# A change to a kernel

A Trainium2 kernel in Tile. Each change is traced through the code before it is run; then its result is given, and at the end why.

## The inputs

From the reference program:

~~~python
D_MODEL = 1024
BATCH = 1
SEQ = 512
DEPTH = 1
GRID_W = 64
CTX_LEN = 256
ATTN_HEADS = 8
ATTN_KV_HEADS = 2
ATTN_GROUP = ATTN_HEADS // ATTN_KV_HEADS
ATTN_HEAD_DIM = 64
WINDOW = 128
ATTN_BLOCK = 128
ROPE_BASE = 10000.0
DN_HEADS = 4
DN_HEAD_DIM = 128
DN_CONV = 5
DN_CHUNK = 64
ATTN_Q_W = ATTN_HEADS * ATTN_HEAD_DIM
ATTN_KV_W = ATTN_KV_HEADS * ATTN_HEAD_DIM
DN_W = DN_HEADS * DN_HEAD_DIM
MIX_W = ATTN_Q_W + DN_W
D_IN = ATTN_Q_W + 2 * ATTN_KV_W + 4 * DN_W + 4 * DN_HEADS
IN_SPLITS = (ATTN_Q_W, ATTN_Q_W + ATTN_KV_W, ATTN_Q_W + 2 * ATTN_KV_W,
             ATTN_Q_W + 2 * ATTN_KV_W + 3 * DN_W, ATTN_Q_W + 2 * ATTN_KV_W + 4 * DN_W)
PEER_HEADS = 8
PEER_N_KEYS = 128
PEER_EXPERTS = PEER_N_KEYS ** 2
PEER_KEY_HALF = 128
PEER_TOPK = 16
PEER_BLOCK = 128
DEEPNORM_ALPHA = (2 * DEPTH) ** 0.25
DEEPNORM_BETA = (8 * DEPTH) ** -0.25
LN_EPS = 1e-6
NEG_INF = -1e30
kernel_name = "hybrid_swa_gdn_peer_dit_layer"
_drawn_inputs = setup_inputs
def setup_inputs(seed: int = 0) -> dict:
    key = jax.random.key(seed)
    ks = jax.random.split(key, 22)
    d = D_MODEL
    def nrm(k, shape, s):
        return jax.random.normal(k, shape, jnp.float32) * s
    dt = jnp.exp(jax.random.uniform(ks[9], (DEPTH, 2, DN_HEADS), jnp.float32,
                                    minval=math.log(1e-3), maxval=math.log(1e-1)))
    return {
        "x": nrm(ks[0], (BATCH, SEQ, d), 1.0),
        "c": nrm(ks[1], (BATCH, d), 1.0),
        "ctx": nrm(ks[2], (BATCH, CTX_LEN, d), 1.0),
        "c_ctx": nrm(ks[3], (d,), 1.0),
        "w_ada": nrm(ks[4], (DEPTH, d, 6 * d), d ** -0.5),
        "b_ada": nrm(ks[5], (DEPTH, 6 * d), 0.02),
        "w_in": nrm(ks[6], (DEPTH, d, D_IN), d ** -0.5),
        "conv_w": nrm(ks[7], (DEPTH, DN_CONV, 3 * DN_W), DN_CONV ** -0.5),
        "a_log": jnp.log(jax.random.uniform(ks[8], (DEPTH, 2, DN_HEADS), jnp.float32,
                                            minval=1.0, maxval=16.0)),
        "dt_bias": dt + jnp.log(-jnp.expm1(-dt)),
        "sink": nrm(ks[10], (DEPTH, ATTN_HEADS), 0.5),
        "dn_norm_w": 1.0 + nrm(ks[11], (DEPTH, DN_HEAD_DIM), 0.02),
        "w_out": nrm(ks[12], (DEPTH, MIX_W, d), MIX_W ** -0.5 * DEEPNORM_BETA),
        "ln1_g": 1.0 + nrm(ks[13], (DEPTH, d), 0.02),
        "ln1_b": nrm(ks[14], (DEPTH, d), 0.02),
        "peer_wq": nrm(ks[15], (DEPTH, d, PEER_HEADS * 2 * PEER_KEY_HALF), d ** -0.5),
        "peer_sub_keys": nrm(ks[16], (DEPTH, 2, PEER_N_KEYS, PEER_KEY_HALF), PEER_KEY_HALF ** -0.5),
        "peer_u": nrm(ks[17], (DEPTH, PEER_EXPERTS, d), d ** -0.5),
        "peer_v": nrm(ks[18], (DEPTH, PEER_EXPERTS, d), DEEPNORM_BETA),
        "ln2_g": 1.0 + nrm(ks[19], (DEPTH, d), 0.02),
        "ln2_b": nrm(ks[20], (DEPTH, d), 0.02),
    }
def setup_inputs(seed=0):
    import zlib
    import numpy as np
    out = dict(_drawn_inputs(seed))
    spreads = {}
    factors = {'sink': 8.0, 'dn_norm_w': 4.209, 'ln2_g': 2.84, 'ln2_b': 2.949}
    for name, (base, spread) in spreads.items():
        noise = np.random.default_rng([zlib.crc32(name.encode()), seed]).standard_normal(out[name].shape)
        drawn = base * np.exp(spread * noise) if base else spread * noise
        out[name] = jnp.asarray(drawn.astype(out[name].dtype))
    for name, factor in factors.items():
        out[name] = (out[name] * factor).astype(out[name].dtype)
    return out
~~~

## The kernel

This version passes the check below. Parts that the changes do not touch are left out, as marked.

~~~python
import numpy as np
import concourse.bass as bass
import concourse.tile as tile
from concourse import mybir
import concourse._compat as _compat
def _warn_once_fixed(msg, *args, **kwargs):
    kwargs.pop("level", None)
_compat.warn_once_per_call_stack = _warn_once_fixed
_compat.log.warn_once_per_call_stack = _warn_once_fixed
F32 = mybir.dt.float32
F16 = mybir.dt.float16
BF16 = mybir.dt.bfloat16
I32 = mybir.dt.int32
U32 = mybir.dt.uint32
AF = mybir.ActivationFunctionType
OP = mybir.AluOpType
AX = mybir.AxisListType
D = 1024
T = 512
TC = 256
TA = T + TC
KT = D // 128
ALPHA = 2.0 ** 0.25
EPS = 1e-6
NEG = -1e30
WS = 64.0
PASS = ((0, 0), (0, 1), (1, 0))
C_IDENT, C_TRI, C_NGC, C_NGS, C_RPERM, C_ONES, C_BAND = 0, 1, 3, 5, 7, 8, 9
NC128 = 11
KB = 256
class Ev:
    def __init__(self):
        self.t = None
class Res:
    def __init__(self, items=()):
        self.q = [(0.0, n, i) for n, i in enumerate(items)]
        self.n = len(self.q)
    def give(self, t, item):
        self.n += 1
        self.q.append((t, self.n, item))
        self.q.sort(key=lambda e: e[:2])
class _Task:
    __slots__ = ("gen", "prio", "ready", "join", "pend", "pe")
    def __init__(self, gen, prio, ready):
        self.gen, self.prio, self.ready, self.join, self.pend = gen, prio, ready, 0.0, None
        self.pe = -1.0
class Driver:
    def __init__(self):
        self.free = dict.fromkeys(("PE", "DVE", "ACT", "POOL", "DMA"), 0.0)
        self.ready, self.blocked = [], []
    def add(self, gen, prio=0.0, at=0.0):
        t = _Task(gen, prio, at)
        self._advance(t, None)
# ... lines 54 to 60 left out
        _, res, n = p
# ... lines 62 to 126 left out
def get(res, n=1):
    return ("get", res, n)
def put(res, *items):
    return ("put", res) + items
def p16(n, m=1):
    return ("PE", m * max(0.027, n / 2400.0 + 0.0025))
def p32(n, m=1):
    return ("PE", m * max(0.107 * X["f32"], n * 0.429 * X["f32"] / 512))
def ptr32(m):
    return ("PE", 0.109 * m)
def dv(n, p=0, x=1):
    return ("DVE", 0.068 + n * 1.042e-3 / x + 0.062 * p)
def ac(n, p=0, sb=0):
    return ("ACT", 0.051 + 0.042 * sb + n * 0.833e-3 + 0.093 * p)
def pl(n):
    return ("POOL", 0.1 + 2.2e-3 * n)
def dm(nbytes):
    return ("DMA", nbytes / 360e3)
def later(step):
    return step + ("a",)
X = {'ch': 6.003, 'gt': 9.96, 'ka': 8.11, 'qa': 6.094, 'z': 11.34, 'ad2': 9.268, 'wo': 14.584, 'a1': 5.91, 'a2': 9.456, 'a0': 11.162, 'a3': 12.86, 'o1': 11.964, 'o2': 11.022, 'o0': 14.074, 'o3': 13.159, 'p00': 3.837, 'p01': 4.65, 'p10': 3.269, 'p11': 4.66, 'p20': 2.311, 'p21': 3.974, 'p30': 4.68, 'p31': 5.696, 'p40': 3.96, 'p41': 9.258, 'p50': 8.615, 'p51': 6.158, 'vg': 4.405, 'ga': 4.19, 'k': 5.652, 'v': 3.161, 'q': 5.8, 'cs': 6, 'ro': 6.055, 'vi': 3.515, 'hx': 3.581, 'lPE': 0.19, 'lDVE': 0.184, 'lACT': 0.18, 'lPOOL': 0.13, 'lDMA': 2.0, 'win': 0.177, 'f32': 2.175}
def layer(tc, io, dbg=None):
    nc = tc.nc
    V, A, G, PE = nc.vector, nc.scalar, nc.gpsimd, nc.tensor
# ... lines 151 to 153 left out
    def mm(out, l, r, start, stop):
        PE.matmul(out, lhsT=l, rhs=r, start=start, stop=stop, skip_group_check=True)
    apool = tc.tile_pool(name="arena", bufs=1)
    ppool = tc.tile_pool(name="psum", bufs=1, space=bass.MemoryType.PSUM)
    dpool = tc.tile_pool(name="scratch", bufs=1, space=bass.MemoryType.DRAM)
    with apool as ap_, ppool as pp_, dpool as dp_, tc.manual_schedule():
        _body(tc, nc, V, A, G, PE, io, dbg, drv, sync, mm, ap_, pp_, dp_)
def _body(tc, nc, V, A, G, PE, io, dbg, drv, sync, mm, ap_, pp_, dp_):
    ARENA = int(207.5 * KB)
    arena = ap_.tile([128, ARENA], F32, name="arena")
    banks = [pp_.tile([128, 512], F32, name=f"bank{i}") for i in range(8)]
    modrow = dp_.tile([4, D], F32, name="modrow")
    def reg(kb, shape, dt=F32):
        n = int(np.prod(shape))
        o = int(round(kb * KB))
        words = n if dt != F16 and dt != BF16 else (n + 1) // 2
        assert o + words <= ARENA, (kb, shape)
        a = arena[:, o:o + words]
        if dt != F32:
            a = a.bitcast(dt)
        if len(shape) == 1:
            return a
        names = "abcd"[:len(shape)]
        return a.rearrange(f"p ({' '.join(names)}) -> p {' '.join(names)}",
                           **{c: s for c, s in zip(names[1:], shape[1:])})
    class Bump:
        def __init__(self, kb, end):
            self.o, self.end = kb, end
        def __call__(self, shape, dt=F32):
            r = reg(self.o, shape, dt)
            w = int(np.prod(shape)) * (2 if dt in (F16, BF16) else 4)
            self.o += ((w + 31) // 32 * 32) / 1024.0
            assert self.o <= self.end + 1e-9, (self.o, self.end)
            return r
    def bk(b, shape, dt=F32):
        a = b if dt == F32 else b.bitcast(dt)
        n = int(np.prod(shape))
        a = a[:, 0:n]
        if len(shape) == 1:
            return a
        names = "abc"[:len(shape)]
        return a.rearrange(f"p ({' '.join(names)}) -> p {' '.join(names)}",
                           **{c: s for c, s in zip(names[1:], shape[1:])})
    def bc(ap, *shape):
        return ap.to_broadcast([128] + list(shape))
    def b4(ap):
        return ap[:, None, :].to_broadcast([128, 4, 128])
    def dump(name, ap):
        if name in dbg:
            sync.dma_start(dbg[name], ap)
    C = Bump(0, 17)
    cst = C([NC128, 128])
    m16 = C([15, 128], F16)
    cc = C([KT, 2])
    sT = C([KT, 2])
    modT = C([16, 2])
    c1024 = C([128])
    identb = C([128], BF16)
# ... lines 212 to 223 left out
    sm4 = Res([C([64]) for _ in range(2)])
    ident = cst[:, C_IDENT]
    ident16 = m16[:, 14]
    tri = [cst[:, C_TRI + d] for d in range(2)]
    ngc = [cst[:, C_NGC + d] for d in range(2)]
    ngs = [cst[:, C_NGS + d] for d in range(2)]
    B = Bump(17, 69)
    khT = B([4, TA])
    qhT = B([4, T])
    ktd, vtd = [dp_.tile([6, 128, 4, 128], F32, name=n) for n in ("ktd", "vtd")]
    zsd = dp_.tile([4, 128, T], F32, name="zsd")
    B = Bump(69, 101)
    qhl = [B([4, T], F16) for _ in range(2)]
    kzhl = [[B([TA], F16) for _ in range(2)] for _ in range(2)]
    vahl = [B([6, 128], F16) for _ in range(2)]
    Pslots = Res([B([640]) for _ in range(2)])
    PTslots = Res([B([2, 5, 128], F16) for _ in range(2)])
    oa_ = B([8, 64])
    B = Bump(69, 101)
    w0 = B([KT, 144])
    w0h = [B([KT, 144], F16) for _ in range(2)]
    mod1 = B([2048])
    bA = B([2048])
    hfs = Res([reg(49 + 2 * i, [512]) for i in range(10)])
    hhl = [reg(101, [KT, TA], F16), reg(113, [KT, TA], F16)]
    mix = [[reg(101 + 4 * t + 2 * j, [KT, 128], F16) for j in range(2)] for t in range(4)]
    o_acc = reg(61, [4, 4, 128])
    wst = Res([reg(125 + 4 * i, [KT, 128]) for i in range(2)])
    whl = Res([(reg(133 + 4 * i, [KT, 128], F16), reg(135 + 4 * i, [KT, 128], F16)) for i in range(2)])
    raws = Res([reg(141 + 3.125 * i, [774]) for i in range(2)])
    accs = Res([reg(147.25 + 3.125 * i, [770]) for i in range(2)])
    Sbuf = [[reg(178.5 + 2 * (2 * d + i), [4, 128]) for i in range(2)] for d in range(2)]
    rbuf = [[reg(kb + 2 * d, [4, 128]) for kb in (186.5, 145.5)] for d in range(2)]
    rsl = [Res([]), Res([])]
    vbuf = [reg(190.5 + 2 * d, [4, 128]) for d in range(2)]
    gtb = reg(143, [4, 128])
    oscr = reg(145, [128])
    x_sb = reg(154.5, [4, D])
    ctx_sb = reg(170.5, [2, D])
    adas = [reg(178.5 + 8 * i, [4, 512]) for i in range(3)]
    ada_first = Res(adas + [reg(17 + 8 * i, [4, 512]) for i in range(3)])
    ada = Res([])
    adacc = [[reg(kb, [512]), reg(90, [512])] for kb in (202.5, 37)]
    adab = Res([reg(92, [512])])
    cs = reg(86, [2, T])
    def unit(*kbs):
        return [reg(kb, [4, 128]) for kb in kbs]
    def solve_slot(kb, ky, kz):
        return dict(a16=reg(kb, [4, 128], F16), p=reg(kb + 1, [4, 128], F16), y=reg(ky, [4, 128], F16),
                    z=reg(kz, [4, 128], F16), z32=reg(kb, [4, 128]))
    units = Res([])
    units_early = [unit(*[kb + 2 * i for i in range(5)]) for kb in (154.5, 164.5)]
    units_ada, units_late = unit(*[194.5 + 2 * i for i in range(5)]), unit(*[125 + 2 * i for i in range(5)])
    solves = Res([])
    solves_early = solve_slot(174.5, 176.5, 177.5)
    solves_ada = solve_slot(204.5, 206.5, 100)
    units_mid, solves_mid = unit(*[39 + 2 * i for i in range(5)]), solve_slot(49, 51, 52)
    solves_late = [solve_slot(kb, kb + 2, kb + 3) for kb in (135, 139)]
    pj = tr = gp4 = at3 = Res(banks[0:7])
    obk = Res(banks[7:8])
    def rsqrt(v, r, a):
        n = v.shape[-1]
        yield dv(n)
        V.tensor_scalar(r.bitcast(U32), v.bitcast(U32), 1, None, op0=OP.logical_shift_right)
        yield dv(n)
        V.tensor_scalar(r.bitcast(I32), r.bitcast(I32), -1.0, float(0x5F3759DF), op0=OP.mult, op1=OP.add)
        for _ in range(3):
# ... lines 291 to 296 left out
    def bnhalf(w, src, i):
        V.bn_stats(w[:, 6 * i:6 * i + 6], src[:, i * 512:(i + 1) * 512])
# ... lines 299 to 303 left out
        V.tensor_scalar(v, v, EPS, None, op0=OP.add)
        yield dv(1)
        V.tensor_scalar(r.bitcast(U32), v.bitcast(U32), 1, None, op0=OP.logical_shift_right)
# ... lines 307 to 311 left out
        for _ in range(3):
# ... lines 313 to 316 left out
    def stats(src):
        w = yield get(sm)
        for i in range(2):
            yield later(dv(512))
            bnhalf(w, src, i)
        yield ("join",)
        yield from moments(w)
        return w
    def fetch(dst, src, nbytes, to, key, ev):
        yield dm(128 * nbytes)
        sync.dma_start(dst, src)
        to[key] = dst
        yield ("set", ev)
    ev_c0, ev_c1 = Ev(), Ev()
    ev_mod, ev_xn = Ev(), [Ev() for _ in range(6)]
    ev_xs = [Ev() for _ in range(6)]
    ev_rstd = Ev()
    ev_hT = Ev()
    rst6 = C([6])
    tmp6 = C([6])
    def t_const0():
        yield dm(8000)
        sync.dma_start(cc, io["cc"])
        yield dm(8192)
        sync.dma_start(bA[0:2], io["b_ada"][None, 0:2048].to_broadcast([2, 2048]))
        yield ac(16)
        A.activation(sT, cc, AF.Silu)
        yield ("set", ev_c0)
    def t_pads():
        for _, _, r in list(raws.q):
            for o in (0, 514, 772):
                yield pl(2)
                G.memset(r[:, o:o + 2], 0.0)
    def t_const1():
        yield dm(128 * 512)
        sync.dma_start(ident, io["cst"][:, C_IDENT])
        yield ("set", ev_c1)
    ev_c2 = Ev()
    def t_const2():
        yield dm(128 * (NC128 - 1) * 512)
        sync.dma_start(cst[:, 1:NC128], io["cst"][:, 1:NC128])
        yield dm(128 * 15 * 256)
        sync.dma_start(m16, io["m16"])
        yield dm(128 * 240)
        sync.dma_start(convw, io["convw"])
        for i, n in enumerate(("a_log", "dt_bias", "sink")):
            yield dm(4096)
            sync.dma_start(gpar[:, i], io[n][None, :].to_broadcast([128, 8]))
        yield dm(512)
        sync.dma_start(dnw, io["dnw"])
        yield pl(128)
        G.tensor_scalar(c1024, ident, 1024.0, None, op0=OP.mult)
        yield pl(128)
        G.tensor_copy(identb, ident)
        yield pl(256)
        G.tensor_copy(bandb[:, 0:2], cst[:, C_BAND:C_BAND + 2])
        yield pl(128)
        G.tensor_scalar(bandb[:, 2], ident, NEG, None, op0=OP.mult)
        yield pl(8)
        G.tensor_scalar(nsink, gpar[:, 2], -1.0, None, op0=OP.mult)
        yield ("set", ev_c2)
    xn = [x_sb[:, t] if t < 4 else ctx_sb[:, t - 4] for t in range(6)]
    def t_x(t):
# ... lines 380 to 397 left out
            V.tensor_scalar(xn[t], xn[t], mean6[:, t:t + 1], rst6[:, t:t + 1], op0=OP.subtract, op1=OP.mult)
        else:
            yield ac(D, 2, 1)
            A.activation(xn[t], xn[t], AF.Identity, scale=rst6[:, t:t + 1], bias=nmr6[:, t:t + 1])
        yield ("set", ev_xn[t])
    def t_rstd():
        for t in range(6):
            yield ev_xs[t]
        yield from rsqrt(var6, rst6, tmp6)
        yield dv(6)
        V.scalar_tensor_tensor(nmr6, mean6, -1.0, rst6, op0=OP.mult, op1=OP.mult)
        yield ("set", ev_rstd)
    def ada_load(ct, hf, slot):
        yield dm(128 * 8192)
        sync.dma_start(slot, io["w_ada"][ct, :, hf * 4:hf * 4 + 4])
    def t_ada1():
        evs = {}
        def load(ct, hf):
            s = yield get(ada_first)
            yield from ada_load(ct, hf, s)
            evs[ct, hf][1] = s
            yield ("set", evs[ct, hf][0])
        def turn(ct, b, ev):
            yield dv(512)
            V.tensor_tensor(mod1[0:2, ct * 512:(ct + 1) * 512], b[0:2], bA[0:2, ct * 512:(ct + 1) * 512], op=OP.add)
            yield put(pj, b)
            yield ev_c1
            yield ptr32(4)
            for i in range(ct * 4, ct * 4 + 4):
                PE.transpose(mps[:, i], mod1[0:2, i * 128:(i + 1) * 128], ident[0:2, 0:2])
            yield ("set", ev)
        left = []
        for ct in range(4):
            for hf in range(2):
                evs[ct, hf] = [Ev(), None]
        for ct in range(4):
            for hf in range(2):
                yield ("spawn", load(ct, hf), 1 + 0.01 * (ct * 2 + hf))
        yield ev_c0
        mb = yield get(obk)
        mps = bk(mb, [16, 2])
        for ct in range(4):
            b = yield get(pj)
            ps = bk(b, [512])
            for hf in range(2):
                yield evs[ct, hf][0]
                w = evs[ct, hf][1]
                yield p32(512, 4)
                for k in range(4):
                    mm(ps[0:2], sT[:, hf * 4 + k], w[:, k], hf + k == 0, hf + k == 4)
                yield put(ada_first, w)
            ev = Ev()
            yield ("spawn", turn(ct, b, ev), 1)
            left.append(ev)
        for ev in left:
            yield ev
        yield later(dv(16))
        V.tensor_copy(modT[:, 0:8], mps[:, 0:8])
        yield dv(16)
        V.tensor_scalar(modT[:, 8:16], mps[:, 8:16], 1.0, None, op0=OP.add)
        yield ("join",)
        yield put(obk, mb)
        for w in adas:
            yield put(ada, w)
        yield ("set", ev_mod)
    ev_ada2 = Ev()
    AD2 = X["ad2"]
    def t_ada2():
        yield ev_hT
        yield ev_c2
        evs = {}
        def load(ct, hf):
            s = yield get(ada)
            yield from ada_load(4 + ct, hf, s)
            evs[ct, hf][1] = s
            yield ("set", evs[ct, hf][0])
        for ct in range(8):
            for hf in range(2):
                evs[ct, hf] = [Ev(), None]
                yield ("spawn", load(ct, hf), AD2 + 0.01 * (ct * 2 + hf))
        evr = [Ev() for _ in range(8)]
        def row(ct, acc, ev):
            bias = yield get(adab)
            yield dm(2048)
            sync.dma_start(bias[0:1], io["b_ada"][None, 2048 + ct * 512:2048 + (ct + 1) * 512])
            b = yield get(obk)
            yield p32(512)
            mm(b[0:1], cst[:, C_ONES, 0:1], acc, True, True)
            yield dv(512)
            V.tensor_tensor(acc[0:1], b[0:1], bias[0:1], op=OP.add)
            yield put(obk, b)
            yield put(adab, bias)
            yield dm(2048)
            sync.dma_start(modrow[ct // 2, (ct % 2) * 512:(ct % 2 + 1) * 512][None, :], acc[0:1])
            yield ("set", ev)
        for ct in range(8):
            if ct > 1:
                yield evr[ct - 2]
            acc = adacc[ct % 2]
            for hf in range(2):
                yield evs[ct, hf][0]
                w = evs[ct, hf][1]
                for k in range(4):
                    s = sT[:, hf * 4 + k, 0:1]
                    if k % 2:
                        dst = w[:, k] if hf + k > 1 else acc[1]
                        yield ac(512, 1, 1)
                        A.activation(dst, w[:, k], AF.Copy, scale=s)
                        if hf + k > 1:
                            yield later(pl(512))
                            G.tensor_tensor(acc[1], acc[1], w[:, k], op=OP.add)
                    else:
                        yield later(dv(512, 1))
                        if hf + k == 0:
                            V.tensor_scalar(acc[0], w[:, k], s, None, op0=OP.mult)
                        else:
                            V.scalar_tensor_tensor(acc[0], w[:, k], s, acc[0], op0=OP.mult, op1=OP.add)
                yield ("join",)
                yield put(ada, w)
            yield pl(512)
            G.tensor_tensor(acc[0], acc[0], acc[1], op=OP.add)
            yield ("spawn", row(ct, acc[0], evr[ct]), 1)
        for ev in evr:
            yield ev
        yield ("set", ev_ada2)
        yield put(units, units_ada)
        yield ev_va
        yield put(solves, solves_ada)
    hT_left = [16]
    acc_early = reg(94, [770])
    ev_hk = [[Ev(), Ev()] for _ in range(KT)]
    def t_hT(k, lat):
        tiles = range(4) if lat else range(4, 6)
        o, n, j = (0, T, 0) if lat else (T, TC, 1)
        for t in tiles:
            yield ev_xn[t]
        b = yield get(pj)
        yield ptr32(n // 128)
        for i, t in enumerate(tiles):
            PE.transpose(b[:, i * 128:(i + 1) * 128], xn[t][:, k * 128:(k + 1) * 128], ident)
        yield ev_mod
        hf = yield get(hfs)
        yield later(ac(n, 2))
        A.activation(hhl[0][:, k, o:o + n], b[:, :n], AF.Identity, scale=modT[:, 8 + k, j:j + 1], bias=modT[:, k, j:j + 1])
        if k % 2 and not lat:
            yield later(ac(n, 2))
            A.activation(hf[:, :n], b[:, :n], AF.Identity, scale=modT[:, 8 + k, j:j + 1], bias=modT[:, k, j:j + 1])
        else:
            yield later(dv(n, 2))
            V.tensor_scalar(hf[:, :n], b[:, :n], modT[:, 8 + k, j:j + 1], modT[:, k, j:j + 1], op0=OP.mult, op1=OP.add)
        yield ("join",)
        yield put(pj, b)
        if k % 2:
            yield pl(n)
            G.tensor_tensor(hhl[1][:, k, o:o + n], hf[:, :n], hhl[0][:, k, o:o + n], op=OP.subtract)
        else:
# ... lines 554 to 558 left out
        if hT_left[0] == 0:
# ... lines 560 to 564 left out
            for o in (0, 514, 772):
                yield later(pl(2))
                G.memset(r3[:, o:o + 2], 0.0)
            yield ("join",)
            yield put(raws, r3)
            yield put(accs, reg(56.125, [770]))
    NW, NWF = 21, 2
    evD, evW, Wt, Wst = [Ev() for _ in range(NW)], [Ev() for _ in range(NW)], {}, {}
    ev_w0 = Ev()
    def t_w0():
        yield dm(128 * KT * 144 * 4)
        sync.dma_start(w0, io["w_in0"])
        yield ac(KT * 144, 0, 1)
        A.activation(w0h[0], w0, AF.Copy, scale=WS)
        yield dv(KT * 144)
        V.scalar_tensor_tensor(w0h[1], w0, WS, w0h[0], op0=OP.mult, op1=OP.subtract)
        yield ("set", ev_w0)
    def t_wdma(tis):
        if tis[0]:
            yield evD[tis[0] - 1]
        for ti in tis:
            s = yield get(wst)
            yield ("spawn", fetch(s, io["w_int"][ti], 4096, Wst, ti, evD[ti]), 1.5 if ti < NWF else 4)
    def t_wsplit(tis):
        for ti in tis:
            yield evD[ti]
            hl = yield get(whl)
            s = Wst[ti]
            yield ac(1024, 0, 1)
            A.activation(hl[0], s, AF.Copy, scale=WS)
            yield dv(1024)
            V.scalar_tensor_tensor(hl[1], s, WS, hl[0], op0=OP.mult, op1=OP.subtract)
            yield put(wst, s)
            Wt[ti] = hl
            yield ("set", evW[ti])
    ev_gb = Ev()
    def t_vg():
        yield ev_w0
        yield ev_hT
        for t in range(6):
            b = yield get(pj)
            ps = bk(b, [144])
            for k0 in range(0, KT, 4):
# ... lines 608 to 612 left out
            yield later(ac(128))
            A.activation(vahl_f[:, t], ps[:, 0:128], AF.Copy, scale=1.0 / WS)
            yield dv(16)
            V.tensor_scalar(gb[:, t], ps[:, 128:144], 1.0 / WS, None, op0=OP.mult)
            yield ("join",)
            yield put(pj, b)
        yield ("set", ev_gb)
        yield ev_mod
        yield later(ac(768, 0, 1))
        A.activation(vahl[0], vahl_f, AF.Copy)
        yield ("join",)
        yield pl(768)
        G.tensor_tensor(vahl[1], vahl_f, vahl[0], op=OP.subtract)
        yield ("set", ev_va)
# ... lines 627 to 643 left out
        A.activation(u2, u2, AF.Ln, bias=1.0)
        yield dv(96)
        V.scalar_tensor_tensor(u2, u, 0.0, u2, op0=OP.max, op1=OP.add)
# ... lines 647 to 661 left out
        V.tensor_scalar(ngam.rearrange(fl, d=2), gps[:, 0:2], -1.0, None, op0=OP.mult)
        yield later(ac(48))
        A.activation(egt.rearrange(fl, d=2), gps[:, 2:4], AF.Exp)
        yield dv(48)
        V.tensor_tensor(kds.rearrange(fl, d=2), gps[:, 2:4], ngam.rearrange(fl, d=2), op=OP.add)
# ... lines 667 to 669 left out
        V.tensor_tensor(nbg, ngam, lb, op=OP.add)
# ... lines 671 to 678 left out
        ps = b[:, :n]
# ... lines 680 to 695 left out
    ev_kd = [Ev() for _ in range(4)]
    def store(dst, acc, n, ev):
        yield dm(128 * 512 * n)
        sync.dma_start(dst, acc[:, 0:128 * n].rearrange("p (a b) -> p a b", a=n))
        yield put(accs, acc)
        yield ("set", ev)
    ev_lat = [Ev() for _ in range(12)]
    def evac(dst, b, n, ev, bank):
        yield ac(n)
        A.activation(dst, b[:, :n], AF.Copy, scale=1.0 / WS)
        yield put(bank, b)
        yield ("set", ev)
# ... lines 708 to 713 left out
        bank = obk if ti == 0 else pj
# ... lines 715 to 732 left out
        acc = yield get(accs)
# ... lines 734 to 801 left out
    def t_cs():
        yield ev_mod
        yield dm(128 * 4096)
        sync.dma_start(cs, io["cossin"])
        yield ("set", ev_cs)
    ev_kz = Ev()
    ev_qa = [Ev() for _ in range(4)]
    def rope(raw, b2):
        yield ("PE", 0.858)
        mm(b2, cst[:, C_RPERM], raw, True, True)
        t2 = yield get(raws)
        yield dv(T)
        V.tensor_tensor(t2[:, 0:T], b2, cs[:, 1], op=OP.mult)
        yield pl(T)
        G.tensor_tensor(raw, raw, cs[:, 0], op=OP.mult)
        yield dv(T)
        V.tensor_tensor(raw, raw, t2[:, 0:T], op=OP.add)
        yield put(raws, t2)
# ... lines 820 to 825 left out
        acc = yield get(accs)
# ... lines 827 to 858 left out
        acc = yield get(accs)
# ... lines 860 to 886 left out
        acc = yield get(accs)
# ... lines 888 to 892 left out
    def t_att0():
        for ev in [ev_ada2, ev_conv, ev_kz, ev_va, ev_c2] + ev_qa:
            yield ev
        held = yield get(accs, 3)
        yield put(accs, *[a for a in held if a is not acc_early])
        yield ("set", ev_att0)
# ... lines 899 to 916 left out
        for res, item, ev in ((units, units_mid, ev_um), (solves, solves_mid, ev_sm)):
# ... lines 918 to 936 left out
        at, keb, kd, pt, qe = un
# ... lines 938 to 943 left out
        def mask(i, last):
            mm(g1, identb, bandb[:, None, i].to_broadcast([128, 4, 128]), False, last)
# ... lines 946 to 967 left out
        V.tensor_tensor(at, at, kk, op=OP.mult)
        yield put(gp4, b2)
        yield pl(512)
        G.tensor_tensor(at, at, b4(ident), op=OP.add)
# ... lines 972 to 1067 left out
    def t_vin(d):
        yield ev_ada2
        for h in range(4):
            yield ev_v[h]
        yield put(rsl[d], rbuf[d][0])
        for s in range(6):
            r = yield get(rsl[d])
            yield ("spawn", fetch(r, vtd[order[d][s]], 2048, vin, (s, d), ev_vin[s, d]), 4)
    def t_chain(d):
        yield ev_ada2
        S = None
        for s in range(6):
# ... lines 1080 to 1149 left out
            S = Sn
        yield ("set", ev_chain[d])
    gsl = Res([gtb])
    def put_mix(k0, c, src):
        hi, lo = mix[c]
        yield ac(512)
        A.activation(hi[:, k0:k0 + 4], src, AF.Copy)
        yield dv(512)
        V.tensor_tensor(lo[:, k0:k0 + 4], src, hi[:, k0:k0 + 4], op=OP.subtract)
# ... lines 1159 to 1172 left out
        on = o_acc[:, c]
# ... lines 1174 to 1177 left out
        ps = bk(b, [4, 128])
# ... lines 1179 to 1182 left out
        V.scalar_tensor_tensor(gt, ps, dnw, gt, op0=OP.mult, op1=OP.mult)
# ... lines 1184 to 1191 left out
    TORD = (1, 2, 0, 3)
    def t_attn(i):
# ... lines 1194 to 1197 left out
        lo = max(i - 1, 0)
# ... lines 1199 to 1210 left out
        left = [8]
# ... lines 1212 to 1215 left out
        def head(s, t):
# ... lines 1217 to 1246 left out
            P = yield get(Pslots)
# ... lines 1248 to 1264 left out
            PT = yield get(PTslots)
# ... lines 1266 to 1308 left out
        V.tensor_tensor(dd, dd, es, op=OP.add)
# ... lines 1310 to 1316 left out
        ps = bk(b, [4, 128])
# ... lines 1318 to 1331 left out
    rows = {n: reg(kb, [D]) for n, kb in (("gt1", 33), ("ln1_g", 125), ("ln1_b", 129), ("sc2", 17), ("sh2", 21))}
    xsl = Res([])
    h2hl = [reg(154.5 + 8 * j, [KT, T], F16) for j in range(2)]
    SLOT = {1: 0, 2: 1, 0: 2, 3: 3}
    TILE = {v: k for k, v in SLOT.items()}
    x1d = dp_.tile([T, D], F32, name="x1d")
    h2d = dp_.tile([T, D], F32, name="h2d")
    ev_wo, ev_rows, ev_khall = [Ev(), Ev()], Ev(), Ev()
    ev_h2 = [Ev() for _ in range(4)]
    def t_wo():
        yield ev_p1
        def load(g, hf, k0, ev):
            s = yield get(wost)
            yield dm(128 * 4096)
            sync.dma_start(s, io["w_out"][hf, :, 4 * g + k0:4 * g + k0 + 2])
            w = wo[g][hf]
            yield ac(1024, 0, 1)
            A.activation(w[0][:, k0:k0 + 2], s, AF.Copy, scale=WS)
            yield dv(1024)
            V.scalar_tensor_tensor(w[1][:, k0:k0 + 2], s, WS, w[0][:, k0:k0 + 2], op0=OP.mult, op1=OP.subtract)
            yield put(wost, s)
            yield ("set", ev)
# ... lines 1354 to 1369 left out
    def t_khall():
        for s in range(6):
            for d in range(2):
                yield ev_khu[s, d]
        yield ("set", ev_khall)
    def t_rows():
# ... lines 1376 to 1393 left out
        yield ("set", ev_rows)
    def affine(dst, src, tm, g, b, fast):
        w = yield from stats(src)
        mean, r = w[:, 12:13], w[:, 0:1]
# ... lines 1398 to 1425 left out
        for hf in range(2):
# ... lines 1427 to 1440 left out
        V.scalar_tensor_tensor(tm, x, ALPHA, tm, op0=OP.mult, op1=OP.add)
# ... lines 1442 to 1468 left out
    FAST = (1, 2)
# ... lines 1470 to 1472 left out
    XP = 1.005
# ... lines 1474 to 1524 left out
def _peer(nc, V, A, G, PE, io, dbg, drv, sync, mm, reg, bk, bc, Bump, gp4, at3, obk, h2hl, h2d, x1d, modrow, dp_,
          sm, cst, ident, TILE, ev_h2, ev_gdn, ev_attall, ev_odone, stats, bnhalf, moments, fetch):
    ND = 384
    NE = 128
    NCH = ND // 16
    US, GS = 64.0, 16.0
    GSLOT = 3
    wd = dp_.tile([NE // 8, 128, NCH, 8, 16], F32, name="wd")
# ... lines 1533 to 1542 left out
    def tkset(kb):
        Q = Bump(kb, kb + 12)
        e, f = Q([1024]), Q([640])
        return dict(pa=e[:, 0:640].bitcast(U32).rearrange("p (a h k) -> p a h k", a=5, h=8),
                    eq=e.bitcast(F16).rearrange("p (i k h) -> p i k h", i=16, k=16),
                    cand=f[:, 0:512].rearrange("p (h i) -> p h i", h=8),
                    pf=f.rearrange("p (a h k) -> p a h k", a=5, h=8),
                    best=Q([8, 16]), pos=Q([8, 16]).bitcast(U32), posf=Q([8, 16]), ab=Q([2, 8, 16]), ab16=Q([2, 16, 8], F16),
                    itf=Q([2, 16, 8], F16), ii=Q([3, 16, 8]))
# ... lines 1552 to 1571 left out
    acts = Res([])
    def actr(kb, n):
        return [reg(kb + 1.5 * i, [ND]) for i in range(n)]
    acts0 = actr(97, 2) + actr(148, 3) + actr(7, 3)
# ... lines 1576 to 1603 left out
    def t_qload():
        yield ev_mem0
        yield dm(128 * 1024)
        sync.dma_start(subk, io["subkT"])
        yield dm(8192)
        sync.dma_start(iota16, io["iota16"])
        for hx in range(16):
            s = yield get(qst)
            yield ("spawn", fetch(s, io["wq"][hx], 4096, Qd, hx, evQd[hx]), 18)
    def t_qsplit():
        for hx in range(16):
            yield evQd[hx]
            hl = yield get(qhl)
            yield ac(1024, 0, 1)
            A.activation(hl[0], Qd[hx], AF.Copy, scale=WS)
            yield dv(1024)
            V.scalar_tensor_tensor(hl[1], Qd[hx], WS, hl[0], op0=OP.mult, op1=OP.subtract)
            yield put(qst, Qd[hx])
            Qw[hx] = hl
            yield ("set", evQ[hx])
# ... lines 1624 to 1650 left out
        A.activation(q, bk(b, [2, 128]), AF.Copy, scale=1.0 / WS)
        yield put(wqb, b)
        b = yield get(wqb)
        ps = bk(b, [2, 128])
# ... lines 1655 to 1668 left out
        row, v, i = sc, stop[s][:, hx], itop[s][:, hx]
# ... lines 1670 to 1745 left out
        def hk(ap):
            return ap.rearrange("p h k -> p k h")
# ... lines 1748 to 1789 left out
    def t_gates(s):
# ... lines 1791 to 1796 left out
        ps = bk(b, [3, 128])
# ... lines 1798 to 1802 left out
        def twice(n):
            return bc(ps[:, n, :, None], 128, 2)
# ... lines 1805 to 1808 left out
        A.activation(pT[2], twice(2), AF.Copy, scale=1024.0)
        yield dv(256)
        V.scalar_tensor_tensor(pT[3], twice(2), 1024.0, pT[2], op0=OP.mult, op1=OP.subtract)
        yield ("join",)
        yield put(wvb, b)
        left = [8]
        done = Ev()
        def chunk(n):
            tk = slice(n * 16, n * 16 + 16)
            oh = yield get(ohs)
            def col(i):
                return bc(pT[i][:, tk, None], 16, 64, 2)
            keys = iota[:, None].to_broadcast([128, 16, 64, 2])
            def row(i, tok):
                return oh[i][:, tok].rearrange("p a b -> p (a b)")
            yield later(dv(2048, 0, 2))
# ... lines 1825 to 1884 left out
    def t_uload():
        yield ev_h2all
        for e in range(NE):
            s = yield get(ust)
            yield ("spawn", fetch(s, io["peer_ut"][e], 4096, Ud, e, evUd[e]), 74)
    def t_usplit():
        for e in range(NE):
            yield evUd[e]
            hl = yield get(uhl)
            yield ac(1024, 0, 1)
            A.activation(hl[0], Ud[e], AF.Copy, scale=US)
            yield dv(1024)
            V.scalar_tensor_tensor(hl[1], Ud[e], US, hl[0], op0=OP.mult, op1=OP.subtract)
            yield put(ust, Ud[e])
            Uw[e] = hl
            yield ("set", evU[e])
    actd = dp_.tile([NE, 128, ND], F32, name="actd")
    spill = Res([])
    spilled, ev_spill = [], [Ev() for _ in range(NE)]
    NSPILL = 20
# ... lines 1905 to 1923 left out
    def t_act(e, b):
        yield ac(ND)
        A.activation(Aw[e], b[:, 0:ND], AF.Gelu, scale=1.0 / US)
        yield put(ub, b)
        if e in spilled:
            yield dm(128 * 4 * ND)
            sync.dma_start(actd[e], Aw[e])
            yield put(spill, Aw[e])
            yield ("set", ev_spill[e])
        else:
            yield ("set", evA[e])
    def t_aload():
        yield ev_wall
        for e in spilled:
            yield ev_spill[e]
            a = yield get(acts)
            yield dm(128 * 4 * ND)
            sync.dma_start(a, actd[e])
            Aw[e] = a
            yield ("set", evA[e])
    vv = io["peer_v"].rearrange("(a b) d -> a b d", b=128)
    def t_vload():
        yield ev_wall
        for e in range(NE):
            s = yield get(vst)
            yield ("spawn", fetch(s, vv[:, e], 4096, Vd, e, evVd[e]), 73)
    def t_wread():
        yield ev_wall
        for w in range(NE // 8):
            s = yield get(wrs)
            yield ("spawn", fetch(s, wd[w], 12288, Wr, w, evWr[w]), 73)
    def t_vsplit():
        for e in range(NE):
            yield evVd[e]
            hl = yield get(vhl)
            yield ac(1024, 0, 1)
            A.activation(hl[0], Vd[e], AF.Copy)
            yield dv(1024)
            V.tensor_tensor(hl[1], Vd[e], hl[0], op=OP.subtract)
            yield put(vst, Vd[e])
            Vw[e] = hl
            yield ("set", evV[e])
# ... lines 1966 to 1993 left out
        def product(e, s, halves=(0, 1)):
            yield later(p16(512, 3 * len(halves)))
            for n, (i, j) in enumerate(PASS):
                for hf in halves:
                    mm(ybank[s, hf], Gw[e][i][:, s * 128:(s + 1) * 128], Vw[e][j][:, hf * 512:(hf + 1) * 512],
                       e == 0 and n == 0, e == NE - 1 and n == 2)
# ... lines 2000 to 2013 left out
    TAIL = 7
# ... lines 2015 to 2048 left out
    def t_gu(p, r):
        yield dm(128 * 4096)
        yield dv(1024, 1)
        V.scalar_tensor_tensor(scr, r, 1.0, h2g, op0=OP.mult, op1=OP.mult, accum_out=gact[:, p:p + 1])
        yield put(grow, r)
        gu_left[0] -= 1
        if gu_left[0] == 0:
            yield ac(128, 0, 1)
            A.activation(gact, gact, AF.Gelu)
            yield dv(128)
            V.tensor_tensor(gact, gact, ggate, op=OP.mult)
            yield ("set", ev_ga)
# ... lines 2061 to 2080 left out
    def t_frows():
        yield ev_gv
        yield dm(128 * 4096)
        sync.dma_start(frows["gt2"], modrow[3][None, :].to_broadcast([128, D]))
        for n in ("ln2_g", "ln2_b"):
            yield dm(128 * 4096)
            sync.dma_start(frows[n], io[n][None, :].to_broadcast([128, D]))
        yield ac(D, 0, 1)
        A.activation(frows["gt2"], frows["gt2"], AF.Copy, scale=1.0 / GS)
        yield ("set", ev_fr)
    def t_final(s):
# ... lines 2092 to 2098 left out
        yield ac(D, 0, 1)
        A.activation(x, x, AF.Copy, scale=ALPHA)
        w = yield get(sm)
        for hf in range(2):
            sl = slice(hf * 512, (hf + 1) * 512)
            if s == GSLOT:
                yield dv(512)
# ... lines 2106 to 2113 left out
            bnhalf(w, y, hf)
        yield from moments(w)
        for hf in range(2):
            sl = slice(hf * 512, (hf + 1) * 512)
            yield dv(512, 1)
            V.scalar_tensor_tensor(x[:, sl], y[:, sl], w[:, 12:13], frows["ln2_g"][:, sl], op0=OP.subtract, op1=OP.mult)
# ... lines 2120 to 2149 left out
def _constants():
    i = np.arange(128)
    r, c = i[:, None], i[None, :]
    f = np.float32
    cst = np.zeros((128, NC128, 128), f)
    cst[:, C_IDENT] = np.eye(128)
    cst[:, C_TRI] = c >= r
    cst[:, C_TRI + 1] = c <= r
    cst[:, C_NGC] = np.where(c >= r, 0, NEG)
    cst[:, C_NGC + 1] = np.where(c <= r, 0, NEG)
    cst[:, C_NGS] = np.where(c > r, 0, NEG)
    cst[:, C_NGS + 1] = np.where(c < r, 0, NEG)
    for m in range(128):
        if m % 32 < 16:
            cst[m + 16, C_RPERM, m] = -1.0
        else:
            cst[m - 16, C_RPERM, m] = 1.0
    cst[:, C_ONES] = 1.0
    cst[:, C_BAND] = np.where(c >= r, 0, NEG)
    cst[:, C_BAND + 1] = np.where(c <= r, 0, NEG)
    m16 = np.zeros((128, 15, 128), np.float16)
    for l in range(7):
# ... lines 2172 to 2182 left out
        ang = pos[(p % 64) // 32] * freqs[p % 16]
        cs[p, 0] = np.cos(ang)
        cs[p, 1] = np.sin(ang)
    iota = np.broadcast_to(np.arange(128, dtype=np.float16)[None, :], (128, 128))
    return {"cst": cst, "m16": m16, "cossin": cs, "iota": iota,
            "iota16": np.broadcast_to(np.arange(16, dtype=np.float16)[None, :, None, None], (128, 16, 16, 8))}
def _layout(inp):
    g = {k: np.asarray(v) for k, v in inp.items()}
    o = {}
    o["x"] = g["x"][0]
    o["ctx"] = g["ctx"][0]
    o["cc"] = np.stack([g["c"][0], g["c_ctx"]], -1).reshape(KT, 128, 2).transpose(1, 0, 2)
    o["w_ada"] = g["w_ada"][0].reshape(KT, 128, 12, 512).transpose(2, 1, 0, 3)
    o["b_ada"] = g["b_ada"][0]
    w = g["w_in"][0]
    w3 = w.reshape(KT, 128, -1).transpose(1, 0, 2)
    o["w_in0"] = np.concatenate([w3[:, :, 640:768], w3[:, :, 2816:2832]], -1)
    dn = 768
    cols = []
    for base in (dn + 512, dn + 1024, dn):
        cols += [np.arange(base + h * 128, base + (h + 1) * 128) for h in range(4)]
    cols.append(np.arange(512, 640))
    for t in range(4):
        cols.append(np.concatenate([np.arange(t * 64, t * 64 + 64), np.arange((t + 4) * 64, (t + 5) * 64)]))
    cols += [np.arange(dn + 1536 + h * 128, dn + 1536 + (h + 1) * 128) for h in range(4)]
    o["w_int"] = np.stack([w3[:, :, c] for c in cols])
    o["convw"] = g["conv_w"][0].reshape(5, 12, 128).transpose(2, 1, 0)
    o["a_log"] = g["a_log"][0].reshape(8)
    o["dt_bias"] = g["dt_bias"][0].reshape(8)
    o["sink"] = g["sink"][0]
    o["dnw"] = g["dn_norm_w"][0][:, None]
    o["w_out"] = g["w_out"][0].reshape(KT, 128, 2, 512).transpose(2, 1, 0, 3)
    for n in ("ln1_g", "ln1_b", "ln2_g", "ln2_b"):
        o[n] = g[n][0]
    o["wq"] = g["peer_wq"][0].reshape(KT, 128, 16, 128).transpose(2, 1, 0, 3)
    o["subkT"] = g["peer_sub_keys"][0].transpose(2, 0, 1)
    o["peer_u"] = g["peer_u"][0]
    o["peer_ut"] = o["peer_u"].reshape(128, 128, KT, 128).transpose(1, 3, 2, 0)
    o["peer_v"] = g["peer_v"][0]
    o.update(_constants())
    return {k: np.ascontiguousarray(v) for k, v in o.items()}
def kernel(**inputs):
    import concourse.bacc as bacc
    from concourse.bass_utils import run_bass_kernel_spmd
    nc = bacc.Bacc("TRN2", target_bir_lowering=False, num_devices=1)
    arrays, io = {}, {}
    for name, a in _layout(inputs).items():
        arrays[f"in_{name}"] = a
        io[name] = nc.dram_tensor(f"in_{name}", a.shape, mybir.dt.from_np(a.dtype), kind="ExternalInput").ap()
    io["out"] = nc.dram_tensor("out_x", (T, D), F32, kind="ExternalOutput").ap()
    with tile.TileContext(nc) as tc:
        layer(tc, io)
    r = run_bass_kernel_spmd(nc, [arrays], core_ids=[0])
    return r.results[0]["out_x"].reshape(1, T, D)
~~~

## The check

Each version is built for the chip and then run in the instruction-level simulator with its race detector on. The run must end, and the outputs must be finite and agree with the reference within bounds. A version can fail by a data race, a semaphore race, a deadlock, NaN or inf, wrong values, a read of memory that it has not written, or a refusal by the build. The simulator fills memory that was never written with NaN and refuses most reads of bytes that still belong to an earlier tile. Tile gives a tile its slot at its first write; tiles of one tag take their slots in the order in which the code first writes them, while other ready work may be reordered; a deadlock over slots is found when the kernel is built.

## Change 1, to the kernel above

~~~diff
--- before.py
+++ after.py
@@ -242,8 +242,8 @@
     B = Bump(69, 101)
     w0 = B([KT, 144])
     w0h = [B([KT, 144], F16) for _ in range(2)]
-    mod1 = B([2048])
-    bA = B([2048])
+    mod1 = B([512])
+    bA = B([512])
     hfs = Res([reg(49 + 2 * i, [512]) for i in range(10)])
     hhl = [reg(101, [KT, TA], F16), reg(113, [KT, TA], F16)]
     mix = [[reg(101 + 4 * t + 2 * j, [KT, 128], F16) for j in range(2)] for t in range(4)]
@@ -263,8 +263,9 @@
     adas = [reg(178.5 + 8 * i, [4, 512]) for i in range(3)]
     ada_first = Res(adas + [reg(17 + 8 * i, [4, 512]) for i in range(3)])
     ada = Res([])
-    adacc = [[reg(kb, [512]), reg(90, [512])] for kb in (202.5, 37)]
-    adab = Res([reg(92, [512])])
+    adacc = [reg(kb, [512]) for kb in (202.5, 37)]
+    adab = reg(92, [512])
+    sT32 = reg(204.5, [KT, 16, 2])
     cs = reg(86, [2, T])
     def unit(*kbs):
         return [reg(kb, [4, 128]) for kb in kbs]
@@ -338,9 +339,11 @@
         yield dm(8000)
         sync.dma_start(cc, io["cc"])
         yield dm(8192)
-        sync.dma_start(bA[0:2], io["b_ada"][None, 0:2048].to_broadcast([2, 2048]))
+        yield from ada_bias(bA, 0)
         yield ac(16)
         A.activation(sT, cc, AF.Silu)
+        yield ac(256, 0, 2)
+        A.activation(sT32, sT[:, :, None, :].to_broadcast([128, KT, 16, 2]), AF.Copy)
         yield ("set", ev_c0)
     def t_pads():
         for _, _, r in list(raws.q):
@@ -407,50 +410,41 @@
         yield dv(6)
         V.scalar_tensor_tensor(nmr6, mean6, -1.0, rst6, op0=OP.mult, op1=OP.mult)
         yield ("set", ev_rstd)
-    def ada_load(ct, hf, slot):
-        yield dm(128 * 8192)
-        sync.dma_start(slot, io["w_ada"][ct, :, hf * 4:hf * 4 + 4])
+    def ada_bias(dst, g):
+        for c in range(4):
+            lo = g * 2048 + c * 512
+            yield dm(65536)
+            sync.dma_start(dst[32 * c:32 * c + 32], io["b_ada"][None, lo:lo + 512].to_broadcast([32, 512]))
+    def ada_group(g, ring, prio, ps):
+        evs, ws = [Ev() for _ in range(KT)], {}
+        def load(k):
+            ws[k] = yield get(ring)
+            yield dm(128 * 8192)
+            sync.dma_start(ws[k], io["w_ada"][g, k])
+            yield ("set", evs[k])
+        for k in range(KT):
+            yield ("spawn", load(k), prio + 0.01 * k)
+        for k in range(KT):
+            yield evs[k]
+            yield p32(512)
+            for c in range(4):
+                mm(ps[32 * c:32 * c + 32], sT32[:, k].rearrange("p a b -> p (a b)"), ws[k][:, c], k == 0, k == KT - 1)
+            yield put(ring, ws[k])
     def t_ada1():
-        evs = {}
-        def load(ct, hf):
-            s = yield get(ada_first)
-            yield from ada_load(ct, hf, s)
-            evs[ct, hf][1] = s
-            yield ("set", evs[ct, hf][0])
-        def turn(ct, b, ev):
-            yield dv(512)
-            V.tensor_tensor(mod1[0:2, ct * 512:(ct + 1) * 512], b[0:2], bA[0:2, ct * 512:(ct + 1) * 512], op=OP.add)
-            yield put(pj, b)
-            yield ev_c1
-            yield ptr32(4)
-            for i in range(ct * 4, ct * 4 + 4):
-                PE.transpose(mps[:, i], mod1[0:2, i * 128:(i + 1) * 128], ident[0:2, 0:2])
-            yield ("set", ev)
-        left = []
-        for ct in range(4):
-            for hf in range(2):
-                evs[ct, hf] = [Ev(), None]
-        for ct in range(4):
-            for hf in range(2):
-                yield ("spawn", load(ct, hf), 1 + 0.01 * (ct * 2 + hf))
-        yield ev_c0
         mb = yield get(obk)
         mps = bk(mb, [16, 2])
-        for ct in range(4):
-            b = yield get(pj)
-            ps = bk(b, [512])
-            for hf in range(2):
-                yield evs[ct, hf][0]
-                w = evs[ct, hf][1]
-                yield p32(512, 4)
-                for k in range(4):
-                    mm(ps[0:2], sT[:, hf * 4 + k], w[:, k], hf + k == 0, hf + k == 4)
-                yield put(ada_first, w)
-            ev = Ev()
-            yield ("spawn", turn(ct, b, ev), 1)
-            left.append(ev)
-        for ev in left:
-            yield ev
+        b = yield get(pj)
+        yield ev_c0
+        yield from ada_group(0, ada_first, 1, b)
+        yield dv(512)
+        V.tensor_tensor(mod1, b, bA, op=OP.add)
+        yield put(pj, b)
+        yield ev_c1
+        for c in range(4):
+            rows = slice(32 * c, 32 * c + 2)
+            yield ptr32(4)
+            for i in range(4):
+                PE.transpose(mps[:, c * 4 + i], mod1[rows, i * 128:(i + 1) * 128], ident[rows, rows])
         yield later(dv(16))
         V.tensor_copy(modT[:, 0:8], mps[:, 0:8])
         yield dv(16)
@@ -465,60 +459,16 @@
     def t_ada2():
         yield ev_hT
         yield ev_c2
-        evs = {}
-        def load(ct, hf):
-            s = yield get(ada)
-            yield from ada_load(4 + ct, hf, s)
-            evs[ct, hf][1] = s
-            yield ("set", evs[ct, hf][0])
-        for ct in range(8):
-            for hf in range(2):
-                evs[ct, hf] = [Ev(), None]
-                yield ("spawn", load(ct, hf), AD2 + 0.01 * (ct * 2 + hf))
-        evr = [Ev() for _ in range(8)]
-        def row(ct, acc, ev):
-            bias = yield get(adab)
-            yield dm(2048)
-            sync.dma_start(bias[0:1], io["b_ada"][None, 2048 + ct * 512:2048 + (ct + 1) * 512])
+        for g in (1, 2):
             b = yield get(obk)
-            yield p32(512)
-            mm(b[0:1], cst[:, C_ONES, 0:1], acc, True, True)
+            yield from ada_bias(adab, g)
+            yield from ada_group(g, ada, AD2 + g, b)
+            acc = adacc[g - 1]
             yield dv(512)
-            V.tensor_tensor(acc[0:1], b[0:1], bias[0:1], op=OP.add)
+            V.tensor_tensor(acc, b, adab, op=OP.add)
             yield put(obk, b)
-            yield put(adab, bias)
-            yield dm(2048)
-            sync.dma_start(modrow[ct // 2, (ct % 2) * 512:(ct % 2 + 1) * 512][None, :], acc[0:1])
-            yield ("set", ev)
-        for ct in range(8):
-            if ct > 1:
-                yield evr[ct - 2]
-            acc = adacc[ct % 2]
-            for hf in range(2):
-                yield evs[ct, hf][0]
-                w = evs[ct, hf][1]
-                for k in range(4):
-                    s = sT[:, hf * 4 + k, 0:1]
-                    if k % 2:
-                        dst = w[:, k] if hf + k > 1 else acc[1]
-                        yield ac(512, 1, 1)
-                        A.activation(dst, w[:, k], AF.Copy, scale=s)
-                        if hf + k > 1:
-                            yield later(pl(512))
-                            G.tensor_tensor(acc[1], acc[1], w[:, k], op=OP.add)
-                    else:
-                        yield later(dv(512, 1))
-                        if hf + k == 0:
-                            V.tensor_scalar(acc[0], w[:, k], s, None, op0=OP.mult)
-                        else:
-                            V.scalar_tensor_tensor(acc[0], w[:, k], s, acc[0], op0=OP.mult, op1=OP.add)
-                yield ("join",)
-                yield put(ada, w)
-            yield pl(512)
-            G.tensor_tensor(acc[0], acc[0], acc[1], op=OP.add)
-            yield ("spawn", row(ct, acc[0], evr[ct]), 1)
-        for ev in evr:
-            yield ev
+            yield dm(8192)
+            sync.dma_start(modrow[2 * g - 2:2 * g].rearrange("a (b c) -> (a b) c", b=2), acc[0:128:32])
         yield ("set", ev_ada2)
         yield put(units, units_ada)
         yield ev_va
@@ -2192,7 +2142,7 @@
     o["x"] = g["x"][0]
     o["ctx"] = g["ctx"][0]
     o["cc"] = np.stack([g["c"][0], g["c_ctx"]], -1).reshape(KT, 128, 2).transpose(1, 0, 2)
-    o["w_ada"] = g["w_ada"][0].reshape(KT, 128, 12, 512).transpose(2, 1, 0, 3)
+    o["w_ada"] = g["w_ada"][0].reshape(KT, 128, 3, 4, 512).transpose(2, 0, 1, 3, 4)
     o["b_ada"] = g["b_ada"][0]
     w = g["w_in"][0]
     w3 = w.reshape(KT, 128, -1).transpose(1, 0, 2)
~~~

### Trace

1. Hunks in order.
- H1: `mod1` and `bA` shrink to `[128, 512]` fp32, which moves `bA` down in the 69–101 KiB bump.
- H2: `adacc` becomes two single buffers (202.5 and 37 KiB). `adab` becomes a plain region at 92 KiB. New `sT32` is `[KT,16,2]` fp32 at 204.5 KiB.
- H3: `t_const0` loads the bias by `ada_bias(bA, 0)` and writes `sT32` on ScalarE from a broadcast of `sT`.
- H4: new `ada_bias` (four DMAs, 32 partitions each) and `ada_group` (8 loads, 32 matmuls into four partition quadrants of one bank). `t_ada1` adds over the whole bank and transposes from partitions 32c.
- H5: `t_ada2` runs groups 1 and 2 on PE in the `obk` bank and stores `acc[0:128:32]` to `modrow`.
- H6: the host layout of `w_ada` becomes `[3, KT, 128, 4, 512]`.

2. Space and overlap.
- `w0` takes 1152 words = 4.5 KiB (69–73.5) and `w0h` takes 2 × 2.25 KiB (73.5–78). `mod1` is now 78–80 and `bA` 80–82, both below 101.
- `sT32` is 8·16·2 = 256 words = 1 KiB, at 204.5–205.5 KiB. In words it ends at 52352 + 256 = 52608, within `ARENA` = 53120.
- Does `sT32` collide with `solves_ada = solve_slot(204.5, ...)`? They share bytes, but `yield put(solves, solves_ada)` follows both groups and `ev_ada2`, so every read of `sT32` is emitted earlier.
- `adacc[0]` ends at 204.5 exactly and `adas` ends at 202.5. `adab` (92–94) sits between `cs` (86–90) and `acc_early` (94). None of these overlap `sT32`.

3. Data layout.
- `reshape(KT,128,3,4,512).transpose(2,0,1,3,4)` makes `w_ada[g,k]` of shape `[128,4,512]`, which matches a slot `[4,512]`. The column is g·2048 + c·512 + n and the row is k·128 + p, the same row order as `cc`.
- `sT32[:,k]` flattened is 32 columns alternating latent and context. Output partition 32c+2a+j is therefore conditioning j of chunk c.
- `ada_bias` puts `b_ada[g*2048+c*512 : +512]` on partitions 32c..32c+31. For g=2, c=3 that is 5632..6144, which ends at 6·1024.
- All 128 partitions of `bA`, `adab` and the bank are written before `V.tensor_tensor(mod1, b, bA)`. That instruction has one PSUM input, which is legal.

4. Writing `sT32`. `A.activation(sT32, sT[...broadcast], AF.Copy)` directly follows `A.activation(sT, cc, AF.Silu)` on ScalarE. This is a same-engine read after write on one tile, `arena`, whose semaphores Tile generates. The step `ac(256, 0, 2)` is only a cost. The zero step sits in a free dimension and dim 0 still steps one row. `ada_bias` is defined later in `_body` but is resolved when the generator runs. The lines that start the tasks are left out.

5. Accumulation groups: `mm(ps[32*c:32*c+32], ..., k == 0, k == KT-1)`.
- At k=0, four `start` matmuls hit one bank at partitions 0, 32, 64 and 96. Does a later start clear an earlier group's bits? The Trainium skill, "PSUM — Partial Sum Buffer", states that a first matmul clears bits only in the quadrants it writes, and that groups in different quadrants of a bank are independent. With M=32 each group is exactly one quadrant.
- k=1..6 accumulate and k=7 stops. These are column tiles with full K=128, which that page allows in one bank.
- N=512 fp32 is one bank. Output start 96 is among the positions 0/32/64/96.

6. Slot rings.
- `t_ada1` spawns 8 loads on `ada_first`, which has 6 slots. Loads k=0..5 take slots and k=6, 7 take the slots returned after k=0, 1, so all loads are served.
- In `t_ada2` the ring `ada` has 3 slots, given after `t_ada1`. Load priorities rise with k and each slot is returned after its four matmuls.
- If a later load got a slot ahead of k=0, three held slots could starve it. All three are free at spawn and k=0 is spawned first. The `Res` queue order for blocked tasks is in left-out lines.
- `obk`: `t_ada1` now takes it at the start, and `t_ada2` holds it for a whole group. Another holder appears in `bank = obk if ti == 0 else pj`. A group needs only `ada` slots to finish, so the printed lines show no cycle.

7. Transposes in `t_ada1`: `PE.transpose(mps[:, c*4+i], mod1[rows, i*128:(i+1)*128], ident[rows, rows])`.
- The index is right: block c·4+i covers column c·512 + i·128, as before. `ident[32c:32c+2, 32c:32c+2]` is a 2×2 identity starting at the same partition as the data.
- The old code always used `mod1[0:2]` and `ident[0:2,0:2]`, a single row tile. Now K=2 with operands starting at 0, 32, 64 and 96. The Trainium skill, "TensorE: Matmul & The Clock Gate", states that the row position follows the operands' start partition and that matmuls in distinct row groups run concurrently.
- The destinations are as follows. c=0 writes fp32 columns 0–7 of `mb`, c=1 columns 8–15, c=2 columns 16–23 and c=3 columns 24–31. Each covers all 128 partitions of the same bank, `banks[7]`.
- What separates transpose (c=0, i=3) from (c=1, i=0)? Only `yield ptr32(4)`, a cost step of the Python driver. There is no data dependency, because the columns are disjoint and both read `mod1` from the one add. Tile orders two TensorE instructions by queue order alone.
- The PSUM page states that different row tiles may not access one bank at the same time, that software must synchronise them, and that disjoint columns do not help. All four row positions fall in one tiling mode.
- The conflict is therefore present at each of the three boundaries c→c+1, on every schedule.

8. Store to `modrow`.
- For g=1, rows 0:2 rearranged give `[4,512]`, with row c = (c//2, c%2). For g=2, rows 2:4. The old mapping `modrow[ct//2, ct%2]` with ct = 4(g−1)+c gives the same addresses.
- The source `acc[0:128:32]` picks partitions 0, 32, 64 and 96, which are the latent rows (j=0), as `sT[..., 0:1]` did. The partition step is in dim 0 of a DMA. The one-row step rule is stated for compute engines, and whether the builder accepts this slice cannot be read from the code.

9. Removed waits.
- The `evr` events and the `adab` ring are gone. The refill of `adab` for g=2 is emitted after g=1's add, and Tile orders that write after the read.
- Each g has its own `acc`, so no reuse wait is needed. `ev_ada2` is set after the stores are emitted, and `modrow` is a tracked DRAM tile.
- `adacc[1]` at 37 KiB overlaps an `ada_first` slot (33–41), which is finished before `ev_mod` and so before `ev_hT`.

10. Weighing. Values, layout, accumulation bits and space check out. The certain fault on the printed lines is step 7: transposes from four row tiles write the same PSUM bank with nothing but queue order between them. Ranked below it is a possible build refusal, which would come earlier but which no printed rule establishes. Its candidates are the operands or output at partition 96 and the stepped DMA source. The forecast is a PSUM bank conflict reported as a data race.

Verdict before the run: it fails with a data race (chance of passing: 24 in 100).

### Result

The version failed with a data race.

~~~text
PsumBankConflict: PSUM bank conflict (core 0): PE WRITE(bank7_73) and the earlier PE WRITE(bank7_73) both use PSUM bank 7, partitions 0-31, and nothing orders them: the earlier instruction is PE instruction #60 and engine PE is only synchronized with PE instructions through #56. PSUM collision: two Tensor Engine matmuls from different row tiles (stationary operands at SBUF partitions 0 and 32, tiling mode 32x128) write the same PSUM bank quadrant (partitions 0-127 and 0-127) without ordering. The PE array runs different row tiles of one tiling mode concurrently; on trn2 this is NRT error 1004 (PSUM_COLLISION) at 4 or more fp32 columns per matmul and silently wrong sums at 1-2 columns.
Prior Instruction I-233 :  PE Matmult out=[dt.float32@bank7_73_set+6:[[512, 128], [1, 2]]] in=[dt.float32@arena_65_set:[[53120, 2], [1, 2]], dt.float32@arena_65_set+20352:[[53120, 2], [1, 128]]] start_tensor_calc=True stop_tensor_calc=True is_transpose=True tile_size=(32, 128) tile_position=(0, 0) 
Current Instruction I-235 :  PE Matmult out=[dt.float32@bank7_73_set+8:[[512, 128], [1, 2]]] in=[dt.float32@arena_65_set+1699872:[[53120, 2], [1, 2]], dt.float32@arena_65_set+1719808:[[53120, 2], [1, 128]]] start_tensor_calc=True stop_tensor_calc=True is_transpose=True tile_size=(32, 128) tile_position=(32, 0) 
~~~

## Trying a fix

Trace step 7 found this fault. Instruction I-233 is `c` 0, `i` 3 (bank offset 6, position (0, 0)) and I-235 is `c` 1, `i` 0 (offset 8, position (32, 0)), both in bank 7. A repair must keep every write to `mps` on one row tile; contracting all 128 partitions does so without a wait.

~~~diff
--- before.py
+++ after.py
@@ -445,5 +445,5 @@
             yield ptr32(4)
             for i in range(4):
-                PE.transpose(mps[:, c * 4 + i], mod1[rows, i * 128:(i + 1) * 128], ident[rows, rows])
+                mm(mps[:, c * 4 + i], mod1[:, i * 128:(i + 1) * 128], ident[:, rows], True, True)
         yield later(dv(16))
         V.tensor_copy(modT[:, 0:8], mps[:, 0:8])
~~~

Each matmul now contracts all 128 partitions, so all sixteen use one row tile and queue order suffices. Columns 32c and 32c+1 of `ident` select the same two rows of `mod1` as before; every other row is finite, so its zero product adds nothing. Sixteen outputs of two columns keep their disjoint places in `mb`. The remaining risk is a later fault hidden so far: the long hold of `obk`, the stepped store, or rounding ahead of the top-k choice. Chance of passing: 82 in 100.

The patched version passed the check.

The run confirms that `mm` over all 128 partitions clears the conflict and that nothing hidden behind it fails this check; the patched version was not run on a chip. The patch cures the fault: all writes to `mps` now use one row tile, with no added wait. It gives up transpose mode for multiplications by `ident`, and `ptr32(4)` still costs transposes.

"A repair must keep every write to `mps` on one row tile" is too strong: a bank per row tile, or a completion wait between the row tiles, would also do.

## Why change 1 failed

The deciding rule stands in the Trainium skill, "PSUM — Partial Sum Buffer": two TensorE writes from different row tiles of one tiling mode into one bank and quadrant need ordering by software. Tile gives two PE instructions queue order only.

Before the change the transposes into this bank read `mod1[0:2]` and `ident[0:2, 0:2]` alone, so a single row tile protected them.

On a chip the version would likely be harmed too (not run): each transpose writes 2 fp32 columns, where the page reports silently wrong sums, not error 1004.

The trace in hindsight. The forecast was right. Step 7 decided it, naming the boundary from c=0, i=3 to c=1, i=0 that the message reports.

One clause of step 3 is false: "`bA`, `adab` and the bank are written before `V.tensor_tensor(mod1, b, bA)`". `adab` is written only in `t_ada2`, after `ev_hT`, ahead of its own add.

Steps 4 and 6 rested in part on left-out lines. The build refusal left open in steps 8 and 10 did not occur: the kernel was built with operands and output at partition 96 and with `acc[0:128:32]`. The patched version keeps the output at 96 and that DMA source, and passed; this settles nothing about the chip.

To carry over. When a change moves the SBUF operands of short-contraction matmuls or PE transposes to different start partitions (0, 32, 64, 96), check whether their outputs share a PSUM bank and quadrant. Disjoint columns and PE queue order do not separate different row tiles of one tiling mode.
